# A change to a kernel

A Trainium2 kernel in raw Bass. Each change is traced through the code before it is run; then its result is given, and at the end why.

## The inputs

From the reference program:

~~~python
D_MODEL = 1024
BATCH = 1
SEQ = 512
DEPTH = 2
GRID_W = 64
CTX_LEN = 256
N_EVEN = (DEPTH + 1) // 2
N_ODD = DEPTH // 2
EPS = 1e-6
ROPE_BASE = 10000.0
RET_HEADS = 4
RET_DK = 128
RET_DV = 128
RET_CHUNK = 128
RET_QK = RET_HEADS * RET_DK
RET_VW = RET_HEADS * RET_DV
LRU_WIDTH = 512
LRU_BLOCKS = 8
LRU_BLOCK = LRU_WIDTH // LRU_BLOCKS
LRU_CONV = 4
LRU_C = 8.0
AB_SPLITS = (RET_QK, 2 * RET_QK, 2 * RET_QK + RET_VW, 2 * RET_QK + 2 * RET_VW,
             2 * RET_QK + 2 * RET_VW + LRU_WIDTH)
AB_IN = 2 * RET_QK + 2 * RET_VW + 2 * LRU_WIDTH
AB_MIX = RET_VW + LRU_WIDTH
MLA_HEADS = 16
MLA_NOPE = 64
MLA_ROPE = 32
MLA_V = 64
MLA_Q_RANK = 384
MLA_KV_RANK = 256
MLA_IN = MLA_Q_RANK + MLA_KV_RANK + MLA_ROPE
MLA_Q_BLOCK = 128
MLA_SCALE = (MLA_NOPE + MLA_ROPE) ** -0.5
MOE_GROUPS = 4
MOE_PER_GROUP = 8
MOE_EXPERTS = MOE_GROUPS * MOE_PER_GROUP
MOE_TOPK = 2
MOE_HIDDEN = 512
MOE_BLOCK = 128
kernel_name = 'hybrid_retention_rglru_mla_hmoe_dit'
~~~

The reference program's inputs, by name, type and shape:

~~~text
x: float32 [1, 512, 1024]
c: float32 [1, 1024]
ctx: float32 [1, 256, 1024]
c_ctx: float32 [1024]
ada_w: float32 [2, 1024, 6144]
ada_b: float32 [2, 6144]
norm_g: float32 [2, 2, 1024]
ab_w_in: float32 [1, 1024, 3072]
ab_w_out: float32 [1, 1024, 1024]
ret_decay_logit: float32 [1, 2, 4]
lru_conv_w: float32 [1, 4, 512]
lru_conv_b: float32 [1, 512]
lru_gate_w: float32 [1, 2, 2, 8, 64, 64]
lru_gate_b: float32 [1, 2, 2, 512]
lru_lambda: float32 [1, 2, 512]
mla_w_in: float32 [1, 1024, 672]
mla_q_norm_g: float32 [1, 384]
mla_kv_norm_g: float32 [1, 256]
mla_w_uq: float32 [1, 384, 1536]
mla_w_ukv: float32 [1, 256, 2048]
mla_w_out: float32 [1, 1024, 1024]
moe_group_w: float32 [2, 1024, 4]
moe_group_b: float32 [2, 4]
moe_expert_w: float32 [2, 1024, 32]
moe_expert_b: float32 [2, 32]
moe_w_gate: float32 [2, 32, 1024, 512]
moe_w_up: float32 [2, 32, 1024, 512]
moe_w_down: float32 [2, 32, 512, 1024]
final_norm_g: float32 [1024]
~~~

## The kernel

This version passes the check below. Parts that the changes do not touch are left out, as marked.

~~~python
import math
from contextlib import ExitStack
import numpy as np
import concourse.bass as bass
from concourse import mybir
F32 = mybir.dt.float32
I32 = mybir.dt.int32
ALU = mybir.AluOpType
ACT = mybir.ActivationFunctionType
AX = mybir.AxisListType.X
P = 128
DM = 1024
SEQ = 512
CTX = 256
TOK = CTX + SEQ
DEPTH = 2
KD = DM // P
CT = CTX // P
NT = TOK // P
# ... lines 20 to 22 left out
RH, RD = 4, 128
LW = 512
LT = LW // P
# ... lines 26 to 29 left out
AH, NOPE, ROPE, VD = 16, 64, 32, 64
QR, KVR = 384, 256
MLA_SCALE = (NOPE + ROPE) ** -0.5
G, EPG = 4, 8
E = G * EPG
HID = 512
HT_N = HID // P
CAP = P
ROUTES = G + E
BLOCKS = E + 2 * NT - 1
class Chain:
    def __init__(self, eng, sem, base=0):
        self.eng, self.sem, self.n = eng, sem, base
# ... lines 43 to 57 left out
    def sb(self, name, shape, dt=F32):
        return self.stack.enter_context(self.nc.sbuf_tensor(f"{self.tag}_{name}", shape, dt))
    def ps(self, name, shape, dt=F32):
        return self.stack.enter_context(self.nc.psum_tensor(f"{self.tag}_{name}", shape, dt))
    def sem(self, name):
        self.sems.append(self.nc.alloc_semaphore(f"{self.tag}_{name}"))
        return self.sems[-1]
# ... lines 65 to 67 left out
    V = nc.vector
# ... lines 69 to 88 left out
def carve(space):
    used = [0]
    def piece(_name, shape):
        size = math.prod(shape[1:])
        part = space[:, used[0]:used[0] + size]
        used[0] += size
        if len(shape) == 3:
            return part.rearrange("p (a b) -> p a b", a=shape[1])
        if len(shape) == 4:
            return part.rearrange("p (a b c) -> p a b c", a=shape[1], b=shape[2])
        return part
    return piece
class RowNorm:
# ... lines 102 to 110 left out
    def square(self, act, t):
# ... lines 112 to 115 left out
        nc.scalar.activation(self.junk[:], self.c.X[:, self.t0 + t, :], ACT.Square,
                             accum_out=self.ms[:, col]).then_inc(self.sq_done, 1)
        act.wait_ge(self.sq_done, t + 1)
        nc.scalar.activation(self.root[:, col], self.ms[:, col], ACT.Sqrt, scale=1.0 / DM,
                             bias=self.eps[:]).then_inc(self.root_done, 1)
# ... lines 121 to 124 left out
class NormModulate(RowNorm):
    def __init__(self, nc, c, a, s, layer, sub, t0, x_ready, h_out=None, sb=None, hT_free=None,
                 pairs=1, logits=None):
        sb = sb or s.sb
# ... lines 129 to 135 left out
        self.tp = [s.ps(f"ntp{i}", [P, 4, P]) for i in range(2 * pairs)]
# ... lines 137 to 141 left out
        self.m_ready, self.m_done, self.scaled, self.h_done, self.tr_done, self.ev_act, self.ev_dve = (
            s.sem(n) for n in ("norm_m_ready", "norm_m_done", "norm_scaled", "norm_h_done", "norm_tr_done", "norm_ev_act", "norm_ev_dve"))
# ... lines 144 to 161 left out
    def logits(self, pe, t):
# ... lines 163 to 185 left out
        V = self.nc.vector
# ... lines 187 to 194 left out
    def scale(self, dve, link, t):
        self.inverse(dve, link, t)
        st = 1 if self.t0 + t < CT else 0
        if t >= self.HB:
            dve.wait_ge(self.tr_done, 2 * (t - self.HB) + 2)
            if self.h_out is not None:
                dve.wait_ge(self.h_stored[t % self.HB], 16 * (t // self.HB))
        self.nc.vector.scalar_tensor_tensor(out=self.h[:, t % self.HB, :], in0=self.c.X[:, self.t0 + t, :],
                                            scalar=self.rstd[:, t:t + 1], in1=self.mb[:, st, 1, :],
                                            op0=ALU.mult, op1=ALU.mult).then_inc(self.scaled, 1)
# ... lines 205 to 211 left out
    def transpose(self, pe, t):
        pe.wait_ge(self.h_done, t + 1)
        for half in range(2):
            if t >= self.pairs:
                pe.wait_ge(self.ev_dve if half else self.ev_act, t - self.pairs + 1)
            for j in range(4):
                k = 4 * half + j
                last = self.nc.tensor.transpose(self.bank(t, half)[:, j, :], self.h[:, t % self.HB, k * P:(k + 1) * P],
                                                self.c.ident[:])
            last.then_inc(self.tr_done, 1)
    def first_half(self, act, t):
# ... lines 223 to 225 left out
        self.nc.scalar.copy(self.c.hT[:, 0:4, t * P:(t + 1) * P], self.bank(t, 0)[:]).then_inc(self.ev_act, 1)
    def second_half(self, eng, t, copy=None):
        if t == 0 and self.hT_free:
            self.hT_free(eng)
        eng.wait_ge(self.tr_done, 2 * t + 2)
        (copy or self.nc.vector.tensor_copy)(self.c.hT[:, 4:8, t * P:(t + 1) * P], self.bank(t, 1)[:]).then_inc(self.ev_dve, 1)
# ... lines 232 to 242 left out
def load_rows(eng, c, a, ready):
    for t in range(NT):
        rows = a["ctx"][0, t * P:(t + 1) * P, :] if t < CT else a["x"][0, (t - CT) * P:(t - CT + 1) * P, :]
        eng.dma_start(c.X[:, t, :], rows).then_inc(ready[t], 16)
def ab_project(nc, c, a, k, hT, rows, u, yT, space):
    with Scope(nc, "abp") as s:
        S = 2
# ... lines 250 to 255 left out
        RI = s.sb("ri", [P, 4 * TOK])
        R, I = ([RI[:, (2 * n + i) * TOK:(2 * n + i + 1) * TOK] for i in range(2)] for n in range(2))
# ... lines 258 to 278 left out
        bias0, bias = gt[:, 0:512], s.sb("bias", [P, 512])
# ... lines 280 to 282 left out
        scale, shift = s.sb("scale", [P, 2, KD]), s.sb("shift", [P, 2, KD])
        eps = s.sb("eps", [P, 1])
        ms, root, rstd, tmp = (s.sb(n, [P, NT]) for n in ("ms", "root", "rstd", "tmp"))
        ps = [s.ps(f"ps{i}", [P, 512]) for i in range(RB)]
# ... lines 287 to 314 left out
        UNITS = [(d, ct) for d in range(2) for ct in range(LT)]
# ... lines 316 to 328 left out
        def load_bias(eng, r, buf, ready):
            l, cols = ada_columns(r)
            for st in range(2):
                eng.dma_start(bias_rows(buf, st), a["ada_b"][l, cols].rearrange("(j n) -> j n", n=512)).then_inc(ready, 16)
        @block.sync
        def _(sp):
# ... lines 335 to 344 left out
            def clear_slots(b):
                lo = 0 if b >= E else P // 4
                sp.dma_start(c.ys[b * P + lo:(b + 1) * P, :].rearrange("p (a n) -> p a n", a=4),
                             zero[lo:, None, :].to_broadcast([P - lo, 4, DM // 4])).then_inc(z_stored, 16)
# ... lines 349 to 362 left out
            sp.wait_ge(scaled, NT)
# ... lines 364 to 366 left out
            for dg in range(4):
                for half in range(2):
                    src = a["lru_gate_w"][0, dg // 2, dg % 2].rearrange("(c b) i j -> b i c j", b=2)
                    sp.dma_start(gw[half * LB:(half + 1) * LB, dg, :, half * LB:(half + 1) * LB],
                                 src[half]).then_inc(gw_ready, 16)
            sp.wait_ge(z_set, 1)
            for i in range(len(groups)):
# ... lines 374 to 378 left out
                for n in range(len(ADA_AT)):
                    if ADA_AT[n] == i:
# ... lines 381 to 384 left out
                        if n % KD == KD - 1:
# ... lines 386 to 388 left out
                            for st in range(2):
                                sp.dma_start(c.mods[st, l, cols].rearrange("(j n) -> j n", n=512),
                                             bias_rows(bias, st)).then_inc(stored, 16)
# ... lines 392 to 398 left out
        def _(pool):
# ... lines 400 to 402 left out
            nc.gpsimd.memset(bias[:], 0.0).then_inc(zeroed, 1)
# ... lines 404 to 432 left out
        def _(pe):
# ... lines 434 to 438 left out
            def x_transposes(t):
                pe.wait_ge(scaled, t + 1)
                for half in range(2):
                    if t >= 2:
                        pe.wait_ge(tr_dve if half else tr_act, t - 1)
# ... lines 444 to 447 left out
                    last.then_inc(tr, 1)
# ... lines 449 to 461 left out
            for i, (b, what) in enumerate(groups):
# ... lines 463 to 477 left out
                last.then_inc(mm, 1)
                if last_of_block(i):
                    pe.wait_ge(mm, i + 1)
# ... lines 481 to 500 left out
        def _(act):
# ... lines 502 to 512 left out
            for lo in (0, NT // 2):
                for t in range(lo, lo + NT // 2):
                    act.wait_ge(x_in[t], 16)
                    nc.scalar.activation(junk, c.X[:, t, :], ACT.Square, accum_out=ms[:, t:t + 1]).then_inc(sq, 1)
                    act.wait_ge(sq, t + 1)
                nc.scalar.activation(root[:, lo:lo + NT // 2], ms[:, lo:lo + NT // 2], ACT.Sqrt, scale=1.0 / DM,
                                     bias=eps[:]).then_inc(root_done, 1)
            for t in range(NT):
                act.wait_ge(tr, 2 * t + 1)
# ... lines 522 to 526 left out
            for st, (o, m) in ((1, PARTS[0]), (0, PARTS[1])):
                for kk in range(1, KD, 2):
                    nc.scalar.activation(hT[:, kk, o:o + m], hT[:, kk, o:o + m], ACT.Identity,
                                         scale=scale[:, st, kk:kk + 1], bias=shift[:, st, kk:kk + 1]).then_inc(aff_act, 1)
            act.wait_ge(cleared, 1)
            for i in range(C):
# ... lines 533 to 536 left out
                act.wait_ge(mm, i + 1)
                channels_out(nc.scalar.copy, i).then_inc(ev_act, 1)
            act.wait_ge(p_ready, 16 * (CONV + 5))
            act.wait_ge(n4_done, 1)
            def row_groups(lo, hi):
                for i in range(C + lo, C + hi):
                    b, t = groups[i]
                    act.wait_ge(mm, i + 1)
                    if b == 1:
                        nc.scalar.mul(rows[:, b, t, :], ps[i % RB][:], RD ** -0.5).then_inc(ev_act, 1)
                    else:
                        nc.scalar.copy(rows[:, b, t, :], ps[i % RB][:]).then_inc(ev_act, 1)
            for j, (d, ct) in enumerate(UNITS):
# ... lines 550 to 553 left out
                for g in range(2):
                    for e, (o, m) in enumerate(PARTS):
                        nc.scalar.activation((R, I)[g][j % 2][:, o:o + m], gps[g][e], ACT.Sigmoid,
                                             bias=gb[:, 2 * d + g, ct:ct + 1]).then_inc(sig, 1)
                act.wait_ge(sig, 4 * j + 2)
                nc.scalar.activation(R[j % 2], R[j % 2], ACT.Tanh, scale=n4[:, d * LT + ct:d * LT + ct + 1]).then_inc(th, 1)
                if j < LT:
                    act.wait_ge(y_in, j + 1)
                    nc.scalar.activation(gt[:], gt[:], ACT.Tanh, scale=math.sqrt(2.0 / math.pi)).then_inc(y_out, 1)
# ... lines 563 to 566 left out
        def _(dve):
# ... lines 568 to 570 left out
            def ada_out(r):
                dve.wait_ge(b_ready, 32 * r)
                dve.wait_ge(ring_used, KD * r)
                V.tensor_add(bias[:], aps[:], bias[:]).then_inc(mod_done, 1)
            V.memset(eps[:], EPS).then_inc(eps_set, 1)
            for n, lo in enumerate((0, NT // 2)):
# ... lines 577 to 579 left out
                for t in range(lo, lo + NT // 2):
                    if t >= 2:
                        dve.wait_ge(tr, 2 * (t - 2) + 2)
                    V.tensor_scalar(xn[t % 2], c.X[:, t, :], rstd[:, t:t + 1], None, ALU.mult).then_inc(scaled, 1)
                    if t >= 1:
                        dve.wait_ge(tr, 2 * (t - 1) + 2)
                        V.tensor_copy(hT[:, 4:8, (t - 1) * P:t * P],
                                      ps[2 * ((t - 1) % 2) + 1][:].rearrange("p (n m) -> p n m", m=P)).then_inc(tr_dve, 1)
            dve.wait_ge(tr, 2 * NT)
# ... lines 589 to 625 left out
            for j, (d, ct) in enumerate(UNITS):
# ... lines 627 to 640 left out
                if d == 0:
                    V.tensor_tensor_scan(hs[:, ct, 0:TOK], r_, i_, 0.0, ALU.mult, ALU.add).then_inc(unit_done, 1)
# ... lines 643 to 645 left out
                V.tensor_tensor_scan(xc[:, TOK - 1:CTX - 1:-1], r_[:, TOK - 1:CTX - 1:-1],
                                     i_[:, TOK - 1:CTX - 1:-1], xc[:, 0:1], ALU.mult, ALU.add).then_inc(unit_done, 1)
# ... lines 648 to 654 left out
def small_tables(nc, a, k, s, take, dm):
# ... lines 656 to 660 left out
    ready, io, e_in, e_out, chain, lg_ready, xi_done, dm_done, dcols = (
        s.sem(n) for n in ("ready", "io", "e_in", "e_out", "tchain", "lg_ready", "xi_done", "dm_done", "dcols"))
# ... lines 663 to 688 left out
        V = nc.vector
# ... lines 690 to 706 left out
        link(V.scalar_tensor_tensor(out=k.sp[:], in0=acc[:], scalar=2.0, in1=z[:], op0=ALU.mult, op1=ALU.add))
# ... lines 708 to 715 left out
    def scalar(act):
        act.wait_ge(e_in, 1)
        nc.scalar.activation(e[:], az[:], ACT.Exp).then_inc(e_out, 1)
        act.wait_ge(dcols, 1)
        nc.scalar.activation(k.zeta[:], k.zeta[:], ACT.Exp).then_inc(xi_done, 1)
        nc.scalar.activation(k.dec[:], k.dec[:], ACT.Exp).then_inc(xi_done, 1)
        for d in range(2):
            for h in range(RH):
                lg = k.lg[:, d * RH + h:d * RH + h + 1]
                nc.scalar.activation(k.XI[:, d, h, :], jrow[:, d, :], ACT.Exp, scale=lg).then_inc(xi_done, 1)
                nc.scalar.activation(dm[:, d, h, :], dist[:, d, :], ACT.Exp, scale=lg).then_inc(dm_done, 1)
    return Bodies(sync, early, gpsimd, vector, scalar, tables_done)
def retention(nc, c, a, k, rows, qT, kT, w, w_ready, gate, gate_ready, ms):
    ORDER = (list(range(NT)), list(range(CT))[::-1] + list(range(CT, NT))[::-1])
    with Scope(nc, "ret") as s:
# ... lines 731 to 738 left out
        (trq, trk, evq, evk, vz_done, u_done, st_done, sc, sc_ev, o_done, o_ev, qx_done,
         chain, squared, tail) = (s.sem(n) for n in (
# ... lines 741 to 763 left out
        def _(pe):
            def transposes(t):
                for x, ps, ev, tr in ((q_t, tq, evq, trq), (k_t, tk, evk, trk)):
                    if t >= 1:
                        pe.wait_ge(ev, t)
                    for h in range(RH):
                        last = nc.tensor.transpose(ps[:, h, :], x[:, t, h * RD:(h + 1) * RD], c.ident[:])
                    last.then_inc(tr, 1)
# ... lines 772 to 786 left out
            def scores(t):
                if t >= 2:
                    pe.wait_ge(sc_ev, t - 1)
                for h in range(RH):
                    last = nc.tensor.matmul(sp_[t % 2][:, h, :], kT[:, h, t * P:(t + 1) * P],
                                            qT[:, h, t * P:(t + 1) * P], start=True, stop=True)
                last.then_inc(sc, 1)
            scores(0)
            for t in range(NT):
# ... lines 796 to 806 left out
                last.then_inc(o_done, 1)
        @block.scalar
        def _(act):
            for t in range(NT):
                act.wait_ge(trq, t + 1)
                nc.scalar.copy(qT[:, :, t * P:(t + 1) * P], tq[:]).then_inc(evq, 1)
                act.wait_ge(trk, t + 1)
                nc.scalar.copy(kT[:, :, t * P:(t + 1) * P], tk[:]).then_inc(evk, 1)
            nc.scalar.activation(rows[:, 3], rows[:, 3], ACT.Silu).then_inc(tail, 1)
            for t in range(NT):
                act.wait_ge(o_done, t + 1)
                nc.scalar.copy(rows[:, 0, t, :].rearrange("p (h e) -> p h e", h=RH), op[t % 2][:]).then_inc(o_ev, 1)
        @block.vector
        def _(dve):
            link = Chain(dve, chain)
            V = nc.vector
            def sum_squares(t):
                dve.wait_ge(squared, t + 1)
                V.tensor_reduce(ms[:, t * RH:(t + 1) * RH], rows[:, 1, t].rearrange("p (h e) -> p h e", e=RD),
                                AX, ALU.add).then_inc(tail, 1)
# ... lines 827 to 838 left out
            for t in range(NT):
                if t >= 2:
                    dve.wait_ge(o_done, t - 1)
                for d in range(2):
                    V.tensor_tensor(qx[t % 2][d][:], qT[:, :, t * P:(t + 1) * P], k.XI[:, d], ALU.mult).then_inc(qx_done, 1)
                dve.wait_ge(sc, t + 1)
# ... lines 845 to 849 left out
def ab_output(nc, c, a, gate, rows, yT, w, w_ready, ms):
    with Scope(nc, "abo") as s:
# ... lines 852 to 855 left out
        tp = [s.ps(f"tp{i}", [P, RH, P]) for i in range(2)]
        ps = [s.ps(f"ps{i}", [P, 512]) for i in range(4)]
        chain, root_done, r_done, tr, tr_ev, mm, x_done = (
            s.sem(n) for n in ("chain", "root_done", "r_done", "tr", "tr_ev", "mm", "x_done"))
        logits = tp[0][:].rearrange("p h n -> p (h n)")[:, 0:NT * ROUTES].rearrange("p (t n) -> p t n", t=NT)
        norm = NormModulate(nc, c, a, s, 0, 1, 0, lambda eng, t: eng.wait_ge(x_done, 2 * t + 2), c.h_rows,
                            logits=logits)
# ... lines 863 to 870 left out
        def _(act):
            act.wait_ge(norm.eps_set, 1)
            nc.scalar.activation(root[:], ms[:], ACT.Sqrt, scale=1.0 / RD, bias=norm.eps[:]).then_inc(root_done, 1)
            for t in range(NT):
                act.wait_ge(tr, t + 1)
                nc.scalar.copy(rT[:, :, t * P:(t + 1) * P], tp[t % 2][:]).then_inc(tr_ev, 1)
# ... lines 877 to 909 left out
        def _(pe):
            for t in range(NT):
# ... lines 912 to 916 left out
                last.then_inc(tr, 1)
            pe.wait_ge(w_ready, 16)
            for t in range(NT):
                pe.wait_ge(tr_ev, t + 1)
                for half in range(2):
                    n = 2 * t + half
                    if n >= 4:
                        pe.wait_ge(x_done, n - 3)
# ... lines 925 to 928 left out
                    last.then_inc(mm, 1)
# ... lines 930 to 938 left out
def add_gated(nc, dve, link, c, gate, t, t0, ps, tmp, mm, x_done):
    st = 1 if t0 + t < CT else 0
    for half in range(2):
        n = 2 * t + half
        cols = slice(half * 512, (half + 1) * 512)
        dve.wait_ge(mm, n + 1)
        link(nc.vector.tensor_tensor(tmp[n % 2][:], ps[n % len(ps)][:], gate[:, st, cols], ALU.mult))
        nc.vector.tensor_tensor(c.X[:, t0 + t, cols], c.X[:, t0 + t, cols], tmp[n % 2][:], ALU.add).then_inc(x_done, 1)
# ... lines 947 to 950 left out
def ab_layer(nc, c, a, k):
    with Scope(nc, "ab") as s:
        rows = s.sb("rows", [P, 4, NT, QK])
        yT = s.sb("yT", [P, LT, TOK])
        space = s.sb("w", [P, KD * DM])
# ... lines 956 to 966 left out
def mla_latents(nc, c, a, hT, k):
    IN = QR + KVR + ROPE
    L = NT - CT
    with Scope(nc, "mlat") as s:
# ... lines 971 to 981 left out
        ps = [s.ps(f"ps{i}", [P, 2, 512]) for i in range(2)]
        tq, tk, tr_ = (s.ps(n, [P, 4, P]) for n in ("tq", "tk", "tr"))
        g_ready, mm, ev, sq, root_done, chain, rows_done, qtr, ktr, rtr, q_ev, k_ev, r_ev, set_ = (
            s.sem(n) for n in ("g_ready", "mm", "ev", "sq", "root_done", "chain", "rows_done", "qtr",
# ... lines 986 to 997 left out
        def _(pe):
            pe.wait_ge(k.w_in_ready, 16)
            for t in range(NT):
                if t >= 2:
                    pe.wait_ge(ev, t - 1)
# ... lines 1003 to 1009 left out
                last.then_inc(mm, 1)
            for t in range(NT):
# ... lines 1012 to 1025 left out
                nc.tensor.transpose(tr_[0:ROPE, 0, :], p[:, t, QR + KVR:], c.ident[:]).then_inc(rtr, 1)
        @block.scalar
        def _(act):
            act.wait_ge(set_, 1)
            n = 0
            for t in range(NT):
                act.wait_ge(ev, t + 1)
                for i, (o, m) in enumerate(((0, QR), (QR, KVR))):
# ... lines 1034 to 1036 left out
                    nc.scalar.activation(junk[:, 0:m], p[:, t, o:o + m], ACT.Square, accum_out=ms[:, i, t:t + 1]).then_inc(sq, 1)
                    act.wait_ge(sq, n)
            nc.scalar.activation(root[:, 0], ms[:, 0], ACT.Sqrt, scale=1.0 / QR, bias=eps[:]).then_inc(root_done, 1)
            nc.scalar.activation(root[:, 1], ms[:, 1], ACT.Sqrt, scale=1.0 / KVR, bias=eps[:]).then_inc(root_done, 1)
        @block.vector
        def _(dve):
# ... lines 1043 to 1048 left out
            for t in range(NT):
                dve.wait_ge(mm, t + 1)
                if t >= CT:
                    link(V.tensor_copy(p[:, t, 0:QR], ps[t % 2][:, 0, 0:QR]))
                V.tensor_copy(p[:, t, QR:], ps[t % 2][:, 1, 0:KVR + ROPE]).then_inc(ev, 1)
            dve.wait_ge(g_ready, 48)
            x1, x2 = (p[:, CT:, QR + KVR + i * (ROPE // 2):QR + KVR + (i + 1) * (ROPE // 2)] for i in range(2))
            dve.wait_ge(ev, NT)
# ... lines 1057 to 1075 left out
            for t in range(NT):
                if t >= CT:
                    dve.wait_ge(qtr, t - CT + 1)
                    V.tensor_tensor(k.cqT[:, :, (t - CT) * P:(t - CT + 1) * P], tq[:, 0:QR // P, :],
                                    g[:, 0:QR // P, None].to_broadcast([P, QR // P, P]), ALU.mult).then_inc(q_ev, 1)
                dve.wait_ge(ktr, t + 1)
                V.tensor_tensor(k.ckT[:, :, t * P:(t + 1) * P], tk[:, 0:KVR // P, :],
# ... lines 1083 to 1085 left out
def mla_heads(nc, c, a, k):
    L = NT - CT
    QD = NOPE + ROPE
    HALF = TOK // 2
    with Scope(nc, "mhead") as s:
        wq, wkv = k.wq, k.wkv
        q = k.q
        cs = s.sb("cs", [P, 2, L, ROPE // 2])
        ta, tb = (s.sb(n, [P, AH, ROPE // 2]) for n in ("ta", "tb"))
        ps = [s.ps(f"ps{i}", [P, 512]) for i in range(8)]
        cs_ready, mm, chain, rot, kr_done = (s.sem(n) for n in ("cs_ready", "mm", "chain", "rot", "kr_done"))
# ... lines 1097 to 1099 left out
        groups += [("q", t, b) for t in range(L) for b in range(3)]
        groups += [("k", h, b) for h in range(0, AH, 2) for b in range(2)]
        groups += [("t", h, 0) for h in range(AH)]
        Q_END = NT * 2 + L * 3
        def copy_out(eng_copy, eng_scale, i, kind, x, b):
# ... lines 1105 to 1109 left out
            if kind == "k":
                return [eng_copy(k.KT[0:NOPE, x + j, b * HALF:(b + 1) * HALF], bank[64 * j:64 * j + NOPE, 0:HALF])
                        for j in range(2)]
            return [eng_scale(k.QT[0:QD, x, :], bank[0:QD, :])]
# ... lines 1114 to 1117 left out
        def _(pool):
            for h in range(1, AH):
                nc.gpsimd.tensor_copy(k.KT[NOPE:NOPE + ROPE, h, :], k.KT[NOPE:NOPE + ROPE, 0, :]).then_inc(kr_done, 1)
            pool.wait_ge(kr_done, AH - 1)
        @block.tensor
        def _(pe):
            pe.wait_ge(k.heads_ready, 32)
            wv = wkv[:].rearrange("p k (h two n) -> p k h two n", two=2, n=VD)
            for i, (kind, x, b) in enumerate(groups):
# ... lines 1127 to 1129 left out
                if kind == "v":
                    for j in range(KVR // P):
                        last = nc.tensor.matmul(bank[:], k.ckT[:, j, x * P:(x + 1) * P], wv[:, j, b * 8:(b + 1) * 8, 1, :],
                                                start=(j == 0), stop=(j == KVR // P - 1))
                elif kind == "q":
                    for j in range(QR // P):
                        last = nc.tensor.matmul(bank[:], k.cqT[:, j, x * P:(x + 1) * P], wq[:, j, b * 512:(b + 1) * 512],
                                                start=(j == 0), stop=(j == QR // P - 1))
                elif kind == "k":
                    for j in range(KVR // P):
                        for e in range(2):
                            last = nc.tensor.matmul(bank[64 * e:64 * e + NOPE, 0:HALF], wv[:, j, x + e, 0, :],
                                                    k.ckT[:, j, b * HALF:(b + 1) * HALF],
                                                    start=(j == 0), stop=(j == KVR // P - 1))
                else:
                    pe.wait_ge(rot, L)
                    for t in range(L):
                        last = nc.tensor.transpose(bank[0:QD, t * P:(t + 1) * P], q[:, t, x * QD:(x + 1) * QD], c.ident[:])
                last.then_inc(mm, 1)
        @block.scalar
        def _(act):
            for i in range(0, len(groups), 2):
                act.wait_ge(mm, i + 1)
                copies = copy_out(nc.scalar.copy, lambda o, x: nc.scalar.mul(o, x, MLA_SCALE), i, *groups[i])
                copies[-1].then_inc(evs[0], 1)
        @block.vector
        def _(dve):
            link = Chain(dve, chain)
            V = nc.vector
            dve.wait_ge(cs_ready, 16)
            for i in range(1, len(groups), 2):
                dve.wait_ge(mm, i + 1)
                copies = copy_out(V.tensor_copy, lambda o, x: V.tensor_scalar(o, x, MLA_SCALE, None, ALU.mult),
                                  i, *groups[i])
                copies[-1].then_inc(evs[1], 1)
                if i + 1 == Q_END:
                    dve.wait_ge(evs[0], Q_END // 2)
                    dve.wait_ge(evs[1], Q_END // 2)
                    for t in range(L):
                        x = q[:, t, :].rearrange("p (h n) -> p h n", n=QD)
                        x1, x2 = x[:, :, NOPE:NOPE + ROPE // 2], x[:, :, NOPE + ROPE // 2:]
                        co, si = (cs[:, j, t, None, :].to_broadcast([P, AH, ROPE // 2]) for j in range(2))
                        link(V.tensor_tensor(ta[:], x1, si, ALU.mult))
                        link(V.tensor_tensor(tb[:], x2, si, ALU.mult))
                        link(V.tensor_tensor(x1, x1, co, ALU.mult))
                        link(V.tensor_tensor(x2, x2, co, ALU.mult))
                        link(V.tensor_tensor(x1, x1, tb[:], ALU.subtract))
                        V.tensor_tensor(x2, x2, ta[:], ALU.add).then_inc(rot, 1)
                        dve.wait_ge(rot, t + 1)
# ... lines 1179 to 1199 stand in the diff
            load_gates(sp, c, k.gate, k.gate_ready, 1, 0, 1)
            sp.wait_ge(k.gate_ready, 16)
        @block.tensor
        def _(pe):
            def scores(n):
                h, t = UNITS[n]
                if n >= 2:
                    pe.wait_ge(ex, n - 1)
                for b in range(2):
# ... lines 1209 to 1292 stand in the diff
            norm.load(sp)
            norm.load_router(sp)
# ... lines 1295 to 1312 stand in the diff
                    last = nc.tensor.matmul(ps[n % 4][:], oT[:, j, t * P:(t + 1) * P], w[:, j, half * 512:(half + 1) * 512],
                                            start=(j == 0), stop=(j == KD - 1))
# ... lines 1315 to 1322 stand in the diff
            norm.transpose(pe, L - 1)
# ... lines 1324 to 1333 stand in the diff
                    norm.first_half(act, t - 1)
            norm.first_half(act, L - 1)
        @block.vector
        def _(dve):
            link = Chain(dve, chain)
            norm.prepare(dve)
            for t in range(L):
                if t >= 1:
                    norm.scale(dve, link, t - 1)
                add_gated(nc, dve, link, c, k.gate, t, CT, ps, tmp, mm, x_done)
                if t >= 1:
                    norm.second_half(dve, t - 1)
            norm.scale(dve, link, L - 1)
            norm.second_half(dve, L - 1)
            norm.logits_out(dve)
        @block.gpsimd
        def _(pool):
            for t in range(L):
                norm.shift(pool, t)
def mla_buffers(s):
    k = Box()
    k.KT = s.sb("KT", [P, AH, TOK])
    k.cqT = s.sb("cqT", [P, QR // P, SEQ])
    k.ckT = s.sb("ckT", [P, KVR // P, TOK])
    k.V = s.sb("V", [P, NT, AH * VD])
    IN = QR + KVR + ROPE
    k.w_in = k.V[:].rearrange("p t n -> p (t n)")[:, 0:KD * IN].rearrange("p (k n) -> p k n", k=KD)
    k.w_in_ready = s.sem("w_in_ready")
    return k
def load_w_in(sp, a, k):
    sp.dma_start(k.w_in, a["mla_w_in"][0].rearrange("(k p) n -> p k n", p=P)).then_inc(k.w_in_ready, 16)
def mla_layer(nc, c, a, k):
    L = NT - CT
    with Scope(nc, "mlak") as s:
# ... lines 1368 to 1374 stand in the diff
            k.wkv = s1.sb("wkv", [P, KVR // P, AH * (NOPE + VD)])
            mla_latents(nc, c, a, c.hT, k)
            mla_heads(nc, c, a, k)
        with Scope(nc, "mlawo") as s1:
            k.wo = s1.sb("wo", [P, KD, DM])
            attention(nc, c, a, k)
            mla_output(nc, c, a, k)
def routing(nc, c, a, layer, t0, r, prefetch):
    T = NT - t0
    OVB = T * 2 - 1
    STEPS = T - 1
    NB = E + OVB
    with Scope(nc, f"route{layer}") as s:
        take = carve(c.hT[:].rearrange("p k n -> p (k n)"))
        g4 = [take("g4", [P, T, G]) for i in range(2)]
        t1 = [take("t1", [P, T, 1]) for i in range(5)]
        e8 = [take("e8", [P, T, EPG]) for i in range(5)]
        sel = take("sel", [P, T, G, EPG])
        pick = take("pick", [P, 2, T * E])
        both = take("both", [P, T, E])
        pos, nb, hot, block_of = (take(n, [P, T, E]) for n in ("pos", "nb", "hot", "block_of"))
        chosen = take("chosen", [P, 2, T * E])
        row, blk = (take(n, [P, 2 * T]) for n in ("row", "blk"))
# ... lines 1398 to 1408 left out
        io_ready, m_done, pos_done, chain, hots_done, list_done = (
            s.sem(n) for n in ("io_ready", "m_done", "pos_done", "chain", "hots_done", "list_done"))
# ... lines 1411 to 1438 left out
        def _(dve):
            link = Chain(dve, chain)
# ... lines 1441 to 1443 left out
            def first_hot(out, vals, top, order, tmp, best, n):
                link(V.tensor_reduce(top[:, :, 0], vals, AX, ALU.max))
                link(V.tensor_tensor(tmp, vals, top.to_broadcast([P, T, n]), ALU.is_equal))
                link(V.tensor_tensor(tmp, tmp, order[:, None, :].to_broadcast([P, T, n]), ALU.mult))
                link(V.tensor_reduce(best[:, :, 0], tmp, AX, ALU.max))
# ... lines 1449 to 1453 left out
            link(V.tensor_reduce(e8[0], sel.rearrange("p t g e -> p t e g"), AX, ALU.add))
# ... lines 1455 to 1464 left out
            link(V.tensor_reduce(cnt, cps[:].rearrange("p t e -> p e t"), AX, ALU.add))
# ... lines 1466 to 1483 left out
            for of, into in ((pos, row), (block_of, blk)):
                flat = of.rearrange("p t e -> p (t e)")
                link(V.tensor_tensor(chosen, pick, flat[:, None, :].to_broadcast([P, 2, T * E]), ALU.mult))
# ... lines 1487 to 1491 left out
            for k in range(2):
                half = blk_hot[:, k * T:(k + 1) * T, :]
# ... lines 1494 to 1522 left out
def experts(nc, c, a, layer, t0, r, w):
    with Scope(nc, f"exp{layer}") as s:
        S = len(w.g)
# ... lines 1526 to 1536 left out
        hT = take("hT", [P, HT_N, P])
# ... lines 1538 to 1673 left out
        def _(act):
# ... lines 1675 to 1678 left out
            def x_copy(n, q):
                act.wait_ge(xtr, n + 1)
                nc.scalar.copy(xT[:, 0:4, :], xps[0][:]).then_inc(xt_act, 1)
            def turn(n, q, i, more=True):
# ... lines 1683 to 1691 left out
                def rows_out(rows):
                    act.wait_ge(d_used, n + 1)
                    act.wait_ge(y_free[q], i * 16 + 16)
                    if rows == Q:
                        nc.scalar.copy(y[q][0:Q, 0:HC], yps[0][0:Q, 0:HC])
                        nc.scalar.copy(y[q][0:Q, HC:2 * HC], yps[0][Q:2 * Q, 0:HC]).then_inc(y_act, 1)
                    else:
                        nc.scalar.copy(y[q][0:rows, 0:512], yps[0][0:rows, :]).then_inc(y_act, 1)
# ... lines 1700 to 1715 left out
        def _(dve):
# ... lines 1717 to 1724 left out
            def turn(n, q, i, more=True):
# ... lines 1726 to 1735 left out
                def rows_out(rows):
# ... lines 1737 to 1741 left out
                    else:
                        nc.vector.tensor_copy(hT[:, :, 0:rows], hps[:, :, 0:rows]).then_inc(ht_done, 1)
# ... lines 1744 to 1760 left out
def further_blocks(nc, c, a, layer, t0, r):
    T = NT - t0
    OVB = T * 2 - 1
    with Scope(nc, f"more{layer}") as s:
# ... lines 1765 to 1771 left out
        hT = s.sb("hT", [P, HT_N, P])
# ... lines 1773 to 1849 left out
        def _(dve):
            num = asked(dve)
            with dve.If(num > 0):
                with dve.Fori(0, OVB) as b:
                    with dve.If(b < num):
# ... lines 1855 to 1859 left out
                        nc.vector.tensor_copy(hT[:], hps[:]).then_inc(ht, 1)
                        dve.wait_ge(down, b + 1)
                        nc.vector.tensor_copy(y[:], yps[:]).then_inc(y_done, 1)
def combine(nc, c, a, layer, t0, r, prefetch=None):
    T = NT - t0
    with Scope(nc, f"comb{layer}") as s:
# ... lines 1866 to 1868 left out
        weighed, x_done, chain = s.sem("weighed"), s.sem("x_done"), s.sem("chain")
        gate = s.sb("gate", [P, 1 if t0 else 2, DM])
        gate_ready = s.sem("gate_ready")
        gs, ex = s.sb("gs", [P, T]), s.sb("ex", [P, T])
        exp_done, w_done = s.sem("exp_done"), s.sem("w_done")
        tile_done = lambda eng, t: eng.wait_ge(x_done, t + 1)
# ... lines 1875 to 1888 left out
        def _(pool):
            for t in range(T + 1):
                if t < T:
                    if t >= YB:
                        pool.wait_ge(x_done, t - YB + 1)
# ... lines 1894 to 1902 left out
        def _(act):
            nc.scalar.activation(r.gshift[:, 0:T, :], r.gshift[:, 0:T, :], ACT.Exp).then_inc(exp_done, 1)
            nc.scalar.activation(ex[:], r.eshift[:, 0:T], ACT.Exp).then_inc(exp_done, 1)
# ... lines 1906 to 1916 left out
        def _(dve):
# ... lines 1918 to 1923 left out
            V.tensor_tensor(r.w[:, 1, 0:T], r.w[:, 0, 0:T], ex[:], ALU.mult).then_inc(w_done, 1)
            dve.wait_ge(w_done, 1)
            dve.wait_ge(gate_ready, 16 if t0 else 32)
            for t in range(T + 2):
                if t < T:
# ... lines 1929 to 1934 left out
                    V.tensor_tensor(c.X[:, t0 + t, :], c.X[:, t0 + t, :], y0[:], ALU.add).then_inc(x_done, 1)
# ... lines 1936 to 1965 left out
class FinalNorm(RowNorm):
    def __init__(self, nc, c, a, s, t0, x_ready):
        super().__init__(nc, c, a, s, t0, x_ready, s.sb)
        self.o = s.sb("o", [P, self.T, DM])
        self.o_done, self.stored = s.sem("o_done"), s.sem("stored")
# ... lines 1971 to 1973 left out
    def store(self, sp):
        for t in range(self.T):
            sp.wait_ge(self.o_done, t + 1)
# ... lines 1977 to 1981 left out
    def scale(self, dve, link, t):
        self.inverse(dve, link, t)
        self.nc.vector.scalar_tensor_tensor(out=self.o[:, t, :], in0=self.c.X[:, self.t0 + t, :],
                                            scalar=self.rstd[:, t:t + 1], in1=self.g[:],
                                            op0=ALU.mult, op1=ALU.mult).then_inc(self.o_done, 1)
# ... lines 1987 to 1999 left out
        c.X = s.sb("X", [P, NT, DM])
        c.hT = s.sb("hT", [P, KD, TOK])
        c.lg = s.sb("lg", [P, NT, ROUTES])
        c.ident, c.ones, c.before = (s.sb(n, [P, P]) for n in ("ident", "ones", "before"))
# ... lines 2004 to 2035 left out
        both = np.stack([np.cos(ang), np.sin(ang)]).astype(np.float32)
# ... lines 2037 to 2053 left out
~~~

## The check

Each version is built for the chip and then run in the instruction-level simulator with its race detector on. The run must end, and the outputs must be finite and agree with the reference within bounds. A version can fail by a data race, a semaphore race, a deadlock, NaN or inf, wrong values, a read of memory that it has not written, or a refusal by the build. The simulator fills memory that was never written with NaN and refuses most reads of bytes that still belong to an earlier tile. The race detector takes semaphore waits and drains, with what follows from them, as order. Queue order serves between TensorE's matmuls and transposes, except in the row-tile case below; on another engine it does not order a compute instruction's write after an earlier compute instruction's read, whatever the distance. It also counts as data races, when nothing orders them, two engines on one PSUM bank and 32-partition quadrant, reads included; two matmuls from different row tiles of one tiling mode into one bank and quadrant; and two Pool instructions in which different Q7 cores both read or both write the same 16 partitions, the cores being counted from each operand's start partition. A wait on an engine's compute instruction covers its earlier compute instructions. Most reads of SBUF or PSUM bytes last written under another tensor's name are refused, padding included.

## Change 1, to the kernel above

~~~diff
--- before.py
+++ after.py
@@ -1179,21 +1179,28 @@
 def attention(nc, c, a, k):
     L = NT - CT
     QD = NOPE + ROPE
-    UNITS = [(h, t) for h in range(AH) for t in range(L)]
-    N = len(UNITS)
+    GROUPS = [(j, half) for j in range(AH // 2) for half in range(2)]
+    UNITS = [(2 * j + e, 2 * half + t) for j, half in GROUPS for e in range(2) for t in range(2)]
+    N, M = len(UNITS), len(GROUPS)
+    R = 3
+    QN = 2 * P
+    KEYS = (1, 2, 2, 1)
     with Scope(nc, "att") as s:
-        pr = [k.cqT[:].rearrange("p a b -> p (a b)")[:, i * TOK:(i + 1) * TOK] for i in range(2)]
-        pT = [k.ckT[:, i, :].rearrange("p (n m) -> p n m", m=P) for i in range(2)]
-        nmax = s.sb("nmax", [P, 2])
-        tot = s.sb("tot", [P, 2])
-        inv = s.sb("inv", [P, 2])
+        space = [k.cqT[:].rearrange("p a b -> p (a b)"), k.ckT[:].rearrange("p a b -> p (a b)")]
+        pr = [space[i // 2][:, (i % 2) * TOK:(i % 2 + 1) * TOK] for i in range(R)]
+        flat = c.hT[:].rearrange("p k n -> p (k n)")
+        pT = [flat[:, i * 2 * NT * QN:(i + 1) * 2 * NT * QN].rearrange("p (e k q) -> p e k q", e=2, k=NT) for i in range(2)]
+        nmax, tot, inv = (s.sb(n, [P, R]) for n in ("nmax", "tot", "inv"))
         sc = [s.ps(f"sc{i}", [P, 2, 512]) for i in range(2)]
+        HALF = TOK // 2
         tp = [s.ps(f"tp{i}", [P, 3, P]) for i in range(2)]
         pv = [s.ps(f"pv{i}", [P, 512]) for i in range(2)]
-        sc_done, mx, ex, tr, ev_a, ev_d, pv_done, inv_done, o_done = (
-            s.sem(n) for n in ("sc_done", "mx", "ex", "tr", "ev_a", "ev_d", "pv_done", "inv_done", "o_done"))
+        sc_done, mx, ex, inv_done, scaled, tr, ev_a, ev_d, pv_done, o_done = (
+            s.sem(n) for n in ("sc_done", "mx", "ex", "inv_done", "scaled", "tr", "ev_a", "ev_d", "pv_done", "o_done"))
         block = s.block()
-        HALF = TOK // 2
+        def place(n):
+            h, t = UNITS[n]
+            return pT[n // 4 % 2][:, h % 2, :, (t % 2) * P:(t % 2 + 1) * P]
         @block.sync
         def _(sp):
             sp.dma_start(k.wo[:], a["mla_w_out"][0].rearrange("(k p) n -> p k n", p=P)).then_inc(k.wo_ready, 16)
@@ -1209,84 +1216,100 @@
                     last = nc.tensor.matmul(sc[n % 2][:, b, 0:HALF], k.QT[0:QD, h, t * P:(t + 1) * P],
                                             k.KT[0:QD, h, b * HALF:(b + 1) * HALF], start=True, stop=True)
                 last.then_inc(sc_done, 1)
-            def values(n):
-                h, t = UNITS[n]
-                if n >= 2:
-                    pe.wait_ge(o_done, n - 1)
-                for kt in range(NT):
-                    if kt % 3 == 0:
-                        pe.wait_ge((ev_a, ev_d)[kt // 3], n + 1)
-                    last = nc.tensor.matmul(pv[n % 2][:, 0:VD], pT[n % 2][:, kt, :], k.V[:, kt, h * VD:(h + 1) * VD],
-                                            start=(kt == 0), stop=(kt == NT - 1))
-                last.then_inc(pv_done, 1)
+            def values(g, lo, hi):
+                j, half = GROUPS[g]
+                if lo == 0:
+                    pe.wait_ge(ev_a, 4 * g + 4)
+                    pe.wait_ge(ev_d, 4 * g + 4)
+                    if g >= 2:
+                        pe.wait_ge(o_done, g - 1)
+                for kt in range(lo, hi):
+                    for e in range(2):
+                        h = 2 * j + e
+                        last = nc.tensor.matmul(pv[g % 2][VD * e:VD * (e + 1), 0:QN], k.V[:, kt, h * VD:(h + 1) * VD],
+                                                pT[g % 2][:, e, kt, :], start=(kt == 0), stop=(kt == NT - 1))
+                if hi == NT:
+                    last.then_inc(pv_done, 1)
             scores(0)
+            scores(1)
             for n in range(N):
-                if n + 1 < N:
-                    scores(n + 1)
-                pe.wait_ge(ex, n + 1)
+                if n + 2 < N:
+                    scores(n + 2)
+                pe.wait_ge(scaled, n + 1)
                 for b, ev in ((0, ev_a), (1, ev_d)):
                     if n >= 1:
                         pe.wait_ge(ev, n)
-                    for j in range(3):
-                        kt = 3 * b + j
-                        last = nc.tensor.transpose(tp[b][:, j, :], pr[n % 2][:, kt * P:(kt + 1) * P], c.ident[:])
+                    for i in range(3):
+                        kt = 3 * b + i
+                        last = nc.tensor.transpose(tp[b][:, i, :], pr[n % R][:, kt * P:(kt + 1) * P], c.ident[:])
                     last.then_inc(tr, 1)
-                if n >= 1:
-                    values(n - 1)
-            values(N - 1)
+                if n >= 4:
+                    u = n % 4
+                    values(n // 4 - 1, sum(KEYS[:u]), sum(KEYS[:u + 1]))
+            values(M - 1, 0, NT)
         @block.scalar
         def _(act):
+            def evict(n):
+                if n >= 8 and n % 4 == 0:
+                    act.wait_ge(pv_done, n // 4 - 1)
+                act.wait_ge(tr, 2 * n + 1)
+                nc.scalar.copy(place(n)[:, 0:3, :], tp[0][:]).then_inc(ev_a, 1)
+            def output(g):
+                j, half = GROUPS[g]
+                act.wait_ge(pv_done, g + 1)
+                nc.scalar.copy(k.QT[:, j, half * QN:(half + 1) * QN], pv[g % 2][:, 0:QN]).then_inc(o_done, 1)
             for n in range(N):
                 act.wait_ge(mx, n + 1)
-                if n >= 2:
-                    act.wait_ge(inv_done, n - 1)
-                nc.scalar.activation(pr[n % 2].rearrange("p (b m) -> p b m", b=2), sc[n % 2][:, :, 0:HALF], ACT.Exp,
-                                     bias=nmax[:, n % 2:n % 2 + 1], accum_out=tot[:, n % 2:n % 2 + 1]).then_inc(ex, 1)
-                if n >= 2:
-                    act.wait_ge(pv_done, n - 1)
-                act.wait_ge(tr, 2 * n + 1)
-                nc.scalar.copy(pT[n % 2][:, 0:3, :], tp[0][:]).then_inc(ev_a, 1)
+                if n >= R:
+                    act.wait_ge(tr, 2 * (n - R) + 2)
+                nc.scalar.activation(pr[n % R].rearrange("p (b m) -> p b m", b=2), sc[n % 2][:, :, 0:HALF], ACT.Exp, bias=nmax[:, n % R:n % R + 1],
+                                     accum_out=tot[:, n % R:n % R + 1]).then_inc(ex, 1)
+                if n >= 1:
+                    evict(n - 1)
+                if n >= 8 and n % 4 == 1:
+                    output(n // 4 - 2)
+            evict(N - 1)
+            output(M - 2)
+            output(M - 1)
         @block.vector
         def _(dve):
+            V = nc.vector
             def maximum(n):
                 dve.wait_ge(sc_done, n + 1)
-                if n >= 2:
-                    dve.wait_ge(ex, n - 1)
-                nc.vector.tensor_reduce(nmax[:, n % 2:n % 2 + 1], sc[n % 2][:, :, 0:HALF], mybir.AxisListType.XY,
-                                        ALU.max, negate=True).then_inc(mx, 1)
-            def output(n):
-                h, t = UNITS[n]
+                if n >= R:
+                    dve.wait_ge(ex, n - R + 1)
+                V.tensor_reduce(nmax[:, n % R:n % R + 1], sc[n % 2][:, :, 0:HALF], mybir.AxisListType.XY,
+                                ALU.max, negate=True).then_inc(mx, 1)
+            def scale(n):
+                i = slice(n % R, n % R + 1)
+                dve.wait_ge(ex, n + 1)
+                V.reciprocal(inv[:, i], tot[:, i]).then_inc(inv_done, 1)
                 dve.wait_ge(inv_done, n + 1)
-                dve.wait_ge(pv_done, n + 1)
-                nc.vector.tensor_scalar(k.O[:, t, h * VD:(h + 1) * VD], pv[n % 2][:, 0:VD], inv[:, n % 2:n % 2 + 1],
-                                        None, ALU.mult).then_inc(o_done, 1)
+                V.tensor_scalar(pr[n % R], pr[n % R], inv[:, i], None, ALU.mult).then_inc(scaled, 1)
+            def evict(n):
+                if n >= 8 and n % 4 == 0:
+                    dve.wait_ge(pv_done, n // 4 - 1)
+                dve.wait_ge(tr, 2 * n + 2)
+                V.tensor_copy(place(n)[:, 3:6, :], tp[1][:]).then_inc(ev_d, 1)
             maximum(0)
             for n in range(N):
                 if n + 1 < N:
                     maximum(n + 1)
-                if n >= 2:
-                    dve.wait_ge(pv_done, n - 1)
-                dve.wait_ge(tr, 2 * n + 2)
-                nc.vector.tensor_copy(pT[n % 2][:, 3:6, :], tp[1][:]).then_inc(ev_d, 1)
+                scale(n)
                 if n >= 1:
-                    output(n - 1)
-                if n >= 2:
-                    dve.wait_ge(o_done, n - 1)
-                nc.vector.reciprocal(inv[:, n % 2:n % 2 + 1], tot[:, n % 2:n % 2 + 1]).then_inc(inv_done, 1)
-            output(N - 1)
+                    evict(n - 1)
+            evict(N - 1)
 def mla_output(nc, c, a, k):
     L = NT - CT
     with Scope(nc, "mlao") as s:
-        w, O = k.wo, k.O
+        w = k.wo
         oT = k.QT[:, 0:KD, :]
         tmp = [s.sb(f"tmp{i}", [P, 512]) for i in range(2)]
-        tp = [s.ps(f"tp{i}", [P, 4, P]) for i in range(2)]
         ps = [s.ps(f"ps{i}", [P, 512]) for i in range(4)]
-        tr, ev, mm, x_done, chain = (s.sem(n) for n in ("tr", "ev", "mm", "x_done", "chain"))
-        logits = tp[0][:].rearrange("p h n -> p (h n)")[:, 0:L * ROUTES].rearrange("p (t n) -> p t n", t=L)
+        mm, x_done, chain = (s.sem(n) for n in ("mm", "x_done", "chain"))
+        logits = s.ps("logits", [P, L, ROUTES])[:]
         norm = NormModulate(nc, c, a, s, 1, 1, CT, lambda eng, t: eng.wait_ge(x_done, 2 * t + 2), c.h_rows,
-                            carve(k.KT[:].rearrange("p h n -> p (h n)")), lambda eng: eng.wait_ge(tr, 2 * L),
-                            logits=logits)
+                            carve(k.KT[:].rearrange("p h n -> p (h n)")), logits=logits)
         block = s.block()
         @block.sync
         def _(sp):
@@ -1295,18 +1318,9 @@
             norm.store(sp)
         @block.tensor
         def _(pe):
-            for n in range(2 * L):
-                t, half = divmod(n, 2)
-                if n >= 2:
-                    pe.wait_ge(ev, n - 1)
-                for j in range(4):
-                    m = 4 * half + j
-                    last = nc.tensor.transpose(tp[n % 2][:, j, :], O[:, t, m * P:(m + 1) * P], c.ident[:])
-                last.then_inc(tr, 1)
             pe.wait_ge(k.wo_ready, 16)
             for n in range(2 * L):
                 t, half = divmod(n, 2)
-                pe.wait_ge(ev, 2 * t + 2)
                 if n >= 4:
                     pe.wait_ge(x_done, n - 3)
                 for j in range(KD):
@@ -1315,8 +1329,6 @@
                 last.then_inc(mm, 1)
                 if half and t >= 1:
                     norm.transpose(pe, t - 1)
-                if half and t == 2:
-                    pe.wait_ge(ev, 2 * L)
                 if half and t >= 2:
                     norm.logits(pe, t - 2)
             norm.logits(pe, L - 2)
@@ -1324,10 +1336,6 @@
             norm.logits(pe, L - 1)
         @block.scalar
         def _(act):
-            for n in range(2 * L):
-                t, half = divmod(n, 2)
-                act.wait_ge(tr, n + 1)
-                nc.scalar.copy(oT[:, 4 * half:4 * half + 4, t * P:(t + 1) * P], tp[n % 2][:]).then_inc(ev, 1)
             for t in range(L):
                 norm.square(act, t)
                 if t >= 1:
@@ -1368,7 +1376,6 @@
         k.gate = s.sb("gate", [P, 1, DM])
         k.gate_ready, k.heads_ready, k.wo_ready = (s.sem(n) for n in ("gate_ready", "heads_ready", "wo_ready"))
         k.q = c.hT[:].rearrange("p k n -> p (k n)").rearrange("p (t n) -> p t n", t=L)
-        k.O = k.q[:, :, 0:AH * VD]
         k.QT = s.sb("QT", [P, AH, L * P])
         with Scope(nc, "mlaw") as s1:
             k.wq = s1.sb("wq", [P, QR // P, AH * (NOPE + ROPE)])
~~~

### Trace

1. Hunks in order.
 - `attention` head: units regrouped, `pr` becomes three slots over `cqT`/`ckT`, `pT` moves into `c.hT`, `nmax/tot/inv` become [P,3], and `scaled` and `place` are new.
 - PE: `values` works per group of two heads and two query tiles, writing `pv[64e:64e+64, 0:256]`; scores run two units ahead.
 - ScalarE: exp, `evict` of `tp[0]`, and `output` into `k.QT`.
 - VectorE: maximum, `scale` in place on `pr`, `evict` of `tp[1]`.
 - `mla_output`: the transposes of `O`, with `tr`, `ev` and `hT_free`, go; `logits` gets its own PSUM tensor.
 - `mla_layer`: `k.O` goes.

2. Shapes. `pT` slot: 2*6*256 = 3072 floats; two slots make 6144 = 8*768, exactly `c.hT`. `cqT` holds 3*512 = 1536 = two `pr` slots; `ckT` holds the third at 0:768. N = 64, M = 16. PSUM in `attention`: `sc` 4 banks, `tp` 2, `pv` 2, total 8, the same declarations as before. `mla_output`: 4 + 1 + 2 (`ntp`, pairs=1) = 7. Could the 576-byte `logits` push `ntp` across a bank? The earlier 1536-byte `tp` tensors, written by PE while others were read by ScalarE, would have collided if tensors were packed without bank rounding, so rounding holds.

3. Index map. n = 4g+2e+t gives h = 2j+e and tile 2*half+t. `place(n)` takes `h % 2` = e and `t % 2`, so n=0..3 fill (0,0),(0,1),(1,0),(1,1), each [P,6,128], halves 0:3 by ScalarE and 3:6 by VectorE. All of `pT[g%2][:, e, kt, :]` is therefore written before `values(g)`. `KEYS` gives kt ranges 0-1, 1-3, 3-5, 5-6: six tiles, `start` at kt 0 and stop at 5.

4. Do two open accumulation groups in one `pv` bank spoil each other? e=0 writes partitions 0-63, e=1 writes 64-127. The Trainium skill's PSUM page says `first_mm` clears bits over the bank times the quadrants written, and that groups in different quadrants are independent. Both use all 128 contraction rows, so there is no second row tile; column start 64 is also used by `bank[64 * e:64 * e + NOPE, ...]`. Lengths: K=128, 64 stationary columns, 256 moving columns. No damage.

5. `sc` reuse. `scores(n+2)` waits `ex >= n+1`, thus exp(n) has read `sc[n%2]`; exp(n) waited `mx >= n+1`, so the maximum has read too. At n=0, `scores(2)` waits ex 1. `maximum(n+1)` and exp(n) are on different pairs of banks. Order is complete.

6. `pr`, `tot`, `nmax`, `inv` with R=3. exp(3) waits `tr >= 2`, both transposes of unit 0. Those waited `scaled >= 1`, so VectorE's reciprocal(0) and scaling(0) are finished: `pr[0]` and `tot[0]` are free. `maximum(3)` waits `ex >= 1`, so `nmax[0]` is free. Does reciprocal(3) overwrite `inv[0]` without order after the read in scaling(0), same engine? It waits `ex >= 4`; exp(3) waited tr 2, which waited scaled 1. The chain orders it; for n=63 it goes through tr 122 and scaled 61. Within `scale`, `inv_done >= n+1` guards the fresh `inv`. The in-place multiply follows exp by `ex` and precedes the transposes by `scaled`.

7. `tp` and `pT`. Transposes of n wait `ev_a` and `ev_d >= n`, so unit n-1 was evicted. Evictions wait tr 2n+1 and 2n+2, matching PE's two increments per unit. Slot reuse: evict(8) on each engine waits `pv_done >= 1`, values(0) complete; evict(60) waits 14, values(13), the last user of slot 1. Units 9-11 follow that wait on their own engines. `values(g)` at n=4g+4 waits both ev counts at 4g+4, including the last unit 4g+3; the tail waits for 64.

8. `pv` and `QT`. `values(g)` waits `o_done >= g-1`, so output(g-2) read the bank. output(g) waits `pv_done >= g+1`. Calls: n=9 gives output(0), n=61 gives output(13), then 14 and 15; all 16 appear once. Can output overwrite `QT` before scores read it? output(g=2j+half) writes `QT[:, j]`, columns of tiles 2*half and 2*half+1. Head j at that half is scored in group 2*(j//2)+half, never later than g, and its scores precede values(g) on PE. For j=1, half=0: read in units 2 and 3, written after values(2). For j=7, half=1: read in group 7, written after group 15. `pv_done` covers all earlier PE reads.

9. Deadlock, middle trip n=20. PE: scores(22) needs exp(20), which needs maximum(20), done in VectorE trip 19, and tr 36, PE trip 17. Transposes(20) need scale(20) and evict(19); VectorE trip 20 first runs maximum(21), whose scores were issued in PE trip 19. evict(19) needs PE trip 19. values(4) starts here and needs o_done 3, output(2), placed at ScalarE trip 17, which needs values(2), finished in PE trip 15. evict(20) needs pv_done 4, values(3), finished in PE trip 19. Tail: evict(63) comes before output(14) on ScalarE, so values(15) gets ev 64 and o_done 14. No cycle; each semaphore has one incrementing engine.

10. `mla_output` data. `oT` chunk j, partition 64e+v is feature (2j+e)*64+v, matching `wo` split as "(k p)". All 128 partitions of `pv` are written before copying, and all 8 chunks in both halves reach `QT`, so the weights read no unwritten bytes.

11. Removed waits. `ev` guarded copies into `oT` and the sharing of `tp[0]` by logits; both uses are gone. `hT_free` guarded `O` in `hT`; now the last `hT` readers are PE in `attention`, an earlier block. Is that crossing ordered? The Scope lines are left out, but the passing `mla_output` read attention's `k.O` and reused `k.KT` with no printed wait, so the block end supplies the order; the new `QT` and `hT` crossings are of that kind. `logits` keeps shape [P, L, ROUTES], and `h_out`, `sb`, `logits` still land on their parameters. PE still waits `x_done` before reusing `ps`.

12. Engine legality: PSUM reads are on ScalarE and VectorE only, writes are fp32, and DMAs touch no PSUM. Storage growth is only three [P,3] tensors.

13. Weighing: no fault was found. The riskiest access is `output` overwriting `k.QT` while later heads are still scored from it; the index map of step 8 with `act.wait_ge(pv_done, g + 1)` closes it. The `inv` overwrite is closed through `tr` and `scaled`. The forecast is a pass.

Verdict before the run: it passes the check (chance of passing: 90 in 100).

### Result

The version passed the check. It also gave the right result on a Trainium2 chip.

## Why change 1 passed

A near version failed with a data race:

~~~text
PsumBankConflict: PSUM bank conflict (core 0): DVE READ(att_sc) and the earlier PE WRITE(att_sc) both use PSUM bank 1, partitions 0-31, and nothing orders them: the earlier instruction is PE instruction #2816 and engine DVE is only synchronized with PE instructions through #2815.
Prior Instruction I-6465 :  PE Matmult out=[dt.float32@att_sc_set+768:[[2560, 128], [1, 256]]] in=[dt.float32@mla_KT_set:[[12288, 96], [1, 256]], dt.float32@mlak_QT_set+128:[[8192, 96], [1, 128]]] start_tensor_calc=True stop_tensor_calc=True tile_size=(128, 128) tile_position=(0, 0) 
[cut]
~~~

From that version to this one (the hunks that bear on the fault; one other is left out):

~~~diff
--- before.py
+++ after.py
@@ -1192,9 +1192,8 @@
         pT = [flat[:, i * 2 * NT * QN:(i + 1) * 2 * NT * QN].rearrange("p (e k q) -> p e k q", e=2, k=NT) for i in range(2)]
         nmax, tot, inv = (s.sb(n, [P, R]) for n in ("nmax", "tot", "inv"))
-        banks = s.ps("sc", [P, 5 * 512])
-        sc = [banks[:, i * TOK:(i + 1) * TOK] for i in range(R)]
-        CUT = [512, 256, 512]
+        sc = [s.ps(f"sc{i}", [P, 2, 512]) for i in range(2)]
+        HALF = TOK // 2
         tp = [s.ps(f"tp{i}", [P, 3, P]) for i in range(2)]
-        pv = s.ps("pv", [P, 2, QN])
+        pv = [s.ps(f"pv{i}", [P, 512]) for i in range(2)]
         sc_done, mx, ex, inv_done, scaled, tr, ev_a, ev_d, pv_done, o_done = (
             s.sem(n) for n in ("sc_done", "mx", "ex", "inv_done", "scaled", "tr", "ev_a", "ev_d", "pv_done", "o_done"))
@@ -1212,10 +1211,9 @@
             def scores(n):
                 h, t = UNITS[n]
-                if n >= R:
-                    pe.wait_ge(ex, n - R + 1)
-                cut = CUT[n % R]
-                for lo, hi in ((0, cut), (cut, TOK)):
-                    last = nc.tensor.matmul(sc[n % R][:, lo:hi], k.QT[0:QD, h, t * P:(t + 1) * P],
-                                            k.KT[0:QD, h, lo:hi], start=True, stop=True)
+                if n >= 2:
+                    pe.wait_ge(ex, n - 1)
+                for b in range(2):
+                    last = nc.tensor.matmul(sc[n % 2][:, b, 0:HALF], k.QT[0:QD, h, t * P:(t + 1) * P],
+                                            k.KT[0:QD, h, b * HALF:(b + 1) * HALF], start=True, stop=True)
                 last.then_inc(sc_done, 1)
             def values(g, lo, hi):
@@ -1260,10 +1258,10 @@
                 j, half = GROUPS[g]
                 act.wait_ge(pv_done, g + 1)
-                nc.scalar.copy(k.QT[:, j, half * QN:(half + 1) * QN], pv[:, g % 2, :]).then_inc(o_done, 1)
+                nc.scalar.copy(k.QT[:, j, half * QN:(half + 1) * QN], pv[g % 2][:, 0:QN]).then_inc(o_done, 1)
             for n in range(N):
                 act.wait_ge(mx, n + 1)
                 if n >= R:
                     act.wait_ge(tr, 2 * (n - R) + 2)
-                nc.scalar.activation(pr[n % R], sc[n % R], ACT.Exp, bias=nmax[:, n % R:n % R + 1],
+                nc.scalar.activation(pr[n % R].rearrange("p (b m) -> p b m", b=2), sc[n % 2][:, :, 0:HALF], ACT.Exp, bias=nmax[:, n % R:n % R + 1],
                                      accum_out=tot[:, n % R:n % R + 1]).then_inc(ex, 1)
                 if n >= 1:
@@ -1281,5 +1279,6 @@
                 if n >= R:
                     dve.wait_ge(ex, n - R + 1)
-                V.tensor_reduce(nmax[:, n % R:n % R + 1], sc[n % R], AX, ALU.max, negate=True).then_inc(mx, 1)
+                V.tensor_reduce(nmax[:, n % R:n % R + 1], sc[n % 2][:, :, 0:HALF], mybir.AxisListType.XY,
+                                ALU.max, negate=True).then_inc(mx, 1)
             def scale(n):
                 i = slice(n % R, n % R + 1)
~~~

The place most easily broken is the PSUM bank shared between scoring and the VectorE maximum, since PE now scores two units ahead. Here `sc = [s.ps(f"sc{i}", [P, 2, 512]) for i in range(2)]` gives each unit two whole banks, and matmul `b` writes only `sc[n % 2][:, b, 0:HALF]`. While `maximum(n)` reads one pair, PE can write only the other pair; it returns to the first after `pe.wait_ge(ex, n - 1)`, and that exp waited `mx`, so both readers are done.

The near version packed three score slots of 768 floats into `banks`, five banks of 512. Slot 0 covers columns 0 to 767 and slot 1 covers 768 to 1535, so both have columns in bank 1 (512 to 1023). Its wait `ex >= n - R + 1` protects only the slot's own earlier unit, not the neighbour in the same bank. The message shows this: PE writes 256 columns from `att_sc_set+768`, the first piece of slot 1, while VectorE reads `att_sc` in bank 1, likely slot 0's maximum, synchronized only through PE #2815, the instruction before that write. The deciding rule is the PSUM page's: guard by bank and quadrant, not by address; the message applies it.

The trace in hindsight. The forecast was right. Step 5 decided it: it names the `ex` wait, the maximum before exp, and "different pairs of banks". The near version also has an `ex` wait and a maximum before exp; what it lacks is the separate banks. Step 5 says this of `maximum(n+1)` against exp(n), while the message's pair is a PE write against the maximum. Recounted: PSUM is 4+2+2 = 8 banks, then 4+1+2 = 7; `pT` fills 2*3072 = 6144 = 8*768; N = 64, M = 16; `output` runs at n = 9 to 61 for groups 0 to 13, then 14 and 15. 

Step 2's bank rounding is inferred from the older `tp`, and step 11's block end order rests on left-out Scope lines; the pass agrees with both. The chip result also supports step 4's two accumulation groups on separate quadrants of one bank.

To carry over. When score tiles are repacked in PSUM to let PE run further ahead, list the banks each slot touches and check that the reuse wait covers every reader of a shared bank and quadrant, not only the slot's own previous user.
